# A change to a kernel

A Trainium2 kernel in Tile for eight cores. Each change is traced through the code before it is run; then its result is given, and at the end why.

## The inputs

From the reference program:

~~~python
D_MODEL = 1024
BATCH = 1
SEQ = 1024
DEPTH = 1
D_MIX = 2 * D_MODEL
D_SSM = D_MIX // 2
SSM_HEAD_DIM = 64
SSM_HEADS = D_SSM // SSM_HEAD_DIM
SSM_GROUPS = 2
SSM_HEADS_PER_GROUP = SSM_HEADS // SSM_GROUPS
D_STATE = 128
D_CONV = 5
CHUNK = 128
D_XBC = D_SSM + 2 * SSM_GROUPS * D_STATE
D_ATTN = D_MIX - D_SSM
ATTN_HEADS = 8
ATTN_HEAD_DIM = D_ATTN // ATTN_HEADS // 2
ATTN_V_DIM = 2 * ATTN_HEAD_DIM
Q_BLOCK = 128
D_IN_PROJ = D_SSM + D_XBC + 2 * SSM_HEADS + 4 * D_ATTN
ALPHA = (2.0 * DEPTH) ** 0.25
BETA = (8.0 * DEPTH) ** -0.25
LN_EPS = 1e-5
RMS_EPS = 1e-5
kernel_name = "hybrid_ssd_diffattn_deepnorm_encoder"
_first_inputs = setup_float32
_narrow_inputs = setup_float32
~~~

The reference program's inputs, by name, type and shape, before any split over the cores:

~~~text
x: bfloat16 [1, 1024, 1024]
ln_emb_g: bfloat16 [1024]
ln_emb_b: bfloat16 [1024]
w_in: bfloat16 [1, 1024, 6688]
conv_w: bfloat16 [1, 5, 1536]
conv_b: bfloat16 [1, 1536]
A_log_fwd: bfloat16 [1, 16]
A_log_bwd: bfloat16 [1, 16]
dt_bias_fwd: bfloat16 [1, 16]
dt_bias_bwd: bfloat16 [1, 16]
D_skip: bfloat16 [1, 16]
ssm_norm_g: bfloat16 [1, 1024]
lambda_q1: bfloat16 [1, 64]
lambda_k1: bfloat16 [1, 64]
lambda_q2: bfloat16 [1, 64]
lambda_k2: bfloat16 [1, 64]
subln_g: bfloat16 [1, 128]
w_out: bfloat16 [1, 2048, 1024]
ln_g: bfloat16 [1, 1024]
ln_b: bfloat16 [1, 1024]
~~~

## The kernel

This version passes the check below.

~~~python
import numpy as np
import ml_dtypes
import concourse.bass as bass
from concourse import mybir
from concourse.libnrt import PhysicalAddress, get_dma_mask_from_physical, logical_to_physical_core_id
AF = mybir.ActivationFunctionType
ALU = mybir.AluOpType
AX = mybir.AxisListType
BF = mybir.dt.bfloat16
F32 = mybir.dt.float32
ALLC = ("core_a", "core_b", "hbm")
GROUPS = [list(range(8))]
ALPHA = 2.0 ** 0.25
EPS = 1e-5
LAM_INIT = 0.8 - 0.6
GUARD = 3600.0
def input_shard_spec():
    return {
        "x": (None, ALLC, None),
        "A_log_fwd": (None, ALLC),
        "A_log_bwd": (None, ALLC),
        "dt_bias_fwd": (None, ALLC),
        "dt_bias_bwd": (None, ALLC),
        "D_skip": (None, ALLC),
    }
def _const_tables():
    pos = np.arange(1024)
    blk, off = pos // 128, pos % 128
    qrow = np.zeros((64, 1024), np.float32)
    for i in range(8):
        ind = (blk == i).astype(np.float32)
        qrow[i] = ind
        qrow[8 + i] = ind
        qrow[16 + i] = ind * off
    krow = np.zeros((8, 64, 1024), np.float32)
    dtile = np.zeros((8, 128, 256), np.float32)
    ar = np.arange(128)
    for h in range(8):
        slope = 2.0 ** -(h + 1)
        for i in range(8):
            s = np.sign(i - blk).astype(np.float32)
            krow[h, i] = -slope * s * 128 * (i - blk)
            krow[h, 8 + i] = slope * s * off
            krow[h, 16 + i] = -slope * s
        krow[h, 32:40] = 1.0
        dtile[h, :, 0:128] = -slope * np.abs(ar[:, None] - ar[None, :])
        dtile[h, :, 128:256] = np.exp(dtile[h, :, 0:128])
    up = (ar[:, None] <= ar[None, :]).astype(np.float32)
    lo = (ar[:, None] >= ar[None, :]).astype(np.float32)
    misc = np.concatenate([np.eye(128, dtype=np.float32), ((ar[:, None] % 32) == np.arange(8)[None, :]).astype(np.float32)], axis=1)
    b = ml_dtypes.bfloat16
    return qrow.astype(b), krow.astype(b), dtile.astype(b), misc.astype(b), np.concatenate([np.eye(128, dtype=np.float32), up, lo, np.ones((128, 128), np.float32)], axis=1)
def kernel(tc, ins, outs):
    nc = tc.nc
    out = outs[0]
    qrow_n, krow_n, dtile_n, misc_n, miscf_n = _const_tables()
    qrow_d = nc.inline_tensor(qrow_n, name="c_qrow")
    krow_d = nc.inline_tensor(krow_n, name="c_krow")
    dtile_d = nc.inline_tensor(dtile_n, name="c_dtile")
    misc_d = nc.inline_tensor(misc_n, name="c_misc")
    miscf_d = nc.inline_tensor(miscf_n, name="c_miscf")
    scr = nc.dram_tensor("scr_rows", [32, 128], F32)
    x, w_in, w_out = ins["x"], ins["w_in"], ins["w_out"]
    pid = nc.sync.partition_id()
    grp = pid // 4
    vpid = nc.vector.partition_id()
    import contextlib
    with contextlib.ExitStack() as st:
        pool = st.enter_context(tc.sbuf_pool(name="sb", bufs=1))
        wk = st.enter_context(tc.sbuf_pool(name="wk", bufs=2))
        pa = st.enter_context(tc.psum_pool(name="pa", bufs=2))
        pb = st.enter_context(tc.psum_pool(name="pb", bufs=4))
        st.enter_context(nc.allow_non_contiguous_dma(reason="column slices"))
        st.enter_context(nc.allow_low_precision(reason="bf16 kernel"))
        SHARE = {"tbc": "ga4", "res1": "g4a", "res2": "wxs", "res3": "ga5", "res0": "xt", "xac": "pT0", "M": "woB",  "xt": "xt", "E": "g8b", "sq2": "pT1", "us": "g2", "R0": "ga4", "R1": "ga5","R2":"ga6","R3":"ga7", "fin0": "hT0", "fin1": "hT1", "fin2": "hT2", "fin3": "hT3", "zt": "pT0", "hw": "g4a", "H0": "g4a", "H1": "wxs", "wbb": "g2c", "wcc": "g4b", "wqk": "g4c", "xe": "g4b", "usq": "g4c",
                 "bca": "g8", "rows": "g8", "dg": "g4d", "cbm": "g4d", "wtm": "g6", "yt": "g6", "cbr": "g4d", "xp": "g2", "u": "g2", "uT": "g2c", "xsT": "g2c", "yT": "g2c"}
        def T(name, shape, dt=BF):
            return pool.tile(shape, dt, name=name, tag=SHARE.get(name, name))
        def PA(dt=F32):
            return pa.tile([128, 1024], dt, name="psa", tag="A")
        def PB(shape, dt=F32):
            return pb.tile(shape, dt, name="psb", tag="B")
        ms = tc.manual_schedule()
        st.enter_context(ms)
        zt = T("zt", [128, 512])
        nc.vector.memset(zt[:], 0.0)
        epsc = T("epsc", [128, 1], F32)
        nc.vector.memset(epsc[:], EPS)
        dmy = T("dmy", [1, 8])
        nc.vector.memset(dmy[:, bass.ds(vpid, 1)], 0.0)
        hTs = [T("hT%d" % q, [128, 10, 2, 128]) for q in range(4)]
        hTr = [T("hTr%d" % q, [128, 2, 128]) for q in range(4)]
        for q in range(4):
            nc.gpsimd.memset(hTs[q][:, 0, :, 126:128], 0.0)
            nc.gpsimd.memset(hTs[q][:, 9, :, 0:2], 0.0)
        dts = T("dts", [128, 8, 4], F32)
        dtr = T("dtr", [128, 8, 4], F32)
        NCH = 4
        ch = [hTs[s][:, 1:9, :, :].rearrange("p r k t -> p r (k t)") for s in range(NCH)]
        cmh = tc.collective(replica_groups=GROUPS, shared_outs=list(ch) + [dtr[:]], sems=NCH + 1)
        cch = cmh.__enter__()
        nc.scalar.preload_act_table_set("natural_log_exp_and_others")
        xt = T("xt", [128, 1024])
        nc.sync.dma_start(out=xt[:, 0:512], in_=x[0, :, 0:512])
        nc.scalar.dma_start(out=xt[:, 512:1024], in_=x[0, :, 512:1024])
        cmisc = T("cmisc", [128, 136])
        nc.sync.dma_start(out=cmisc[:], in_=misc_d[:, :])
        smr = T("smr", [64, 128])
        nc.scalar.dma_start(out=smr[0:8, :], in_=ins["ln_emb_g"][:].rearrange("(k p) -> k p", p=128))
        nc.scalar.dma_start(out=smr[8:16, :], in_=ins["ln_emb_b"][:].rearrange("(k p) -> k p", p=128))
        ident, bmask = cmisc[:, 0:128], cmisc[:, 128:136]
        smc = T("smc", [32, 128])
        def wslice(col, n=128):
            return w_in[0, :, bass.ds(col, n)].rearrange("(k p) c -> p k c", p=128)
        wdt = T("wdt", [128, 8, 32])
        nc.scalar.dma_start(out=wdt[:], in_=w_in[0, :, 2560:2592].rearrange("(k p) c -> p k c", p=128))
        par = T("par", [128, 10])
        smb = T("smb", [1, 2, 128])
        wxs = T("wxs", [128, 8, 128])
        nc.sync.dma_start(out=wxs[:], in_=wslice(1024 + 128 * pid))
        wbb = T("wbb", [128, 8, 128])
        wcc = T("wcc", [128, 8, 128])
        nc.sync.dma_start(out=wbb[:], in_=wslice(2048 + 128 * grp))
        for j in range(2):
            nc.sync.dma_start(out=smc[5 + 5 * j:10 + 5 * j, :], in_=ins["conv_w"][0, :, bass.ds(1024 + 256 * j + 128 * grp, 128)])
        nc.sync.dma_start(out=smc[0:5, :], in_=ins["conv_w"][0, :, bass.ds(128 * pid, 128)])
        smx = T("smx", [1, 128])
        nc.sync.dma_start(out=smx[:], in_=ins["conv_b"][0:1, bass.ds(128 * pid, 128)])
        nc.sync.dma_start(out=smb[:], in_=ins["conv_b"][0:1, bass.ds(1024 + 128 * grp, 384)].rearrange("a (j c) -> a j c", c=128)[:, 0:3:2, :])
        neghalf = T("neghalf", [128, 8], F32)
        nc.gpsimd.memset(neghalf[:], -0.5)
        hrow = T("hrow", [1, 256])
        nc.gpsimd.memset(hrow[:], 0.5)
        va = T("va", [128, 8, 130])
        nc.gpsimd.memset(va[:, :, 128:130], 1.0)
        oq = T("oq", [128, 4])
        nc.gpsimd.memset(oq[:], 0.0)
        nc.gpsimd.memset(oq[:, 0:1], 1.0)
        nc.gpsimd.memset(oq[:, 3:4], 1.0)
        mx32 = T("mx32", [32, 32], F32)
        nc.gpsimd.memset(mx32[:], 0.0)
        xp = T("xp", [128, 1028])
        nc.gpsimd.memset(xp[:, 0:2], 0.0)
        nc.gpsimd.memset(xp[:, 1026:1028], 0.0)
        def rsqrt(dst, src, n, scale):
            tmp = wk.tile([128, n], F32, name="rs_t%d" % n)
            nc.vector.tensor_scalar(tmp[:], src, scale, EPS, op0=ALU.mult, op1=ALU.add)
            nc.gpsimd.tensor_tensor(dst, tmp[:], neghalf[:, 0:n], op=ALU.pow)
        def arsqrt(dst, src, scale):
            nc.scalar.activation(dst, src, AF.Ln, bias=epsc[:], scale=scale)
            nc.scalar.activation(dst, dst, AF.Exp, scale=-0.5)
        st1 = T("st1", [128, 2, 6], F32)
        mv1 = T("mv1", [128, 2], F32)
        rs1 = T("rs1", [128, 1], F32)
        for i in range(2):
            nc.vector.bn_stats(st1[:, i, :], xt[:, i * 512:(i + 1) * 512])
        nc.vector.bn_aggr(mv1[:], st1[:].rearrange("p a b -> p (a b)"))
        arsqrt(rs1[:], mv1[:, 1:2], 1.0)
        xn = T("xn", [128, 1024])
        pwm = PA()
        for i in range(10):
            nc.tensor.matmul(pwm[:, 0:512], lhsT=zt[:, 0:128], rhs=zt[:], start=True, stop=True)
        pgb = PA(BF)
        nc.tensor.transpose(pgb[:, 0:16], smr[0:16, :], ident[0:16, 0:16])
        gb = T("gb", [128, 16], F32)
        nc.scalar.copy(gb[:], pgb[:, 0:16])
        ptx = [PB([128, 256], BF) for q in range(4)]
        def ptk(k):
            return ptx[2 * (k // 4) + k % 2][:, (k % 4) // 2 * 128:(k % 4) // 2 * 128 + 128]
        for s in range(2):
            nc.vector.tensor_scalar(xn[:, s * 512:(s + 1) * 512], xt[:, s * 512:(s + 1) * 512], mv1[:, 0:1], rs1[:], op0=ALU.subtract, op1=ALU.mult)
        for k in range(8):
            nc.tensor.transpose(ptk(k), xn[:, k * 128:(k + 1) * 128], ident)
        for i in range(5):
            nc.tensor.matmul(pwm[:, 0:512], lhsT=zt[:, 0:128], rhs=zt[:], start=True, stop=True)
        for k in (0, 2, 4, 6):
            nc.vector.tensor_scalar(hTr[k // 2][:, k % 2, :], ptk(k), gb[:, k:k + 1], gb[:, 8 + k:9 + k], op0=ALU.mult, op1=ALU.add)
        for k in (1, 3, 5, 7):
            nc.scalar.activation(hTr[k // 2][:, k % 2, :], ptk(k), AF.Identity, bias=gb[:, 8 + k:9 + k], scale=gb[:, k:k + 1])
        for j, n in ((2, "dt_bias_fwd"), (3, "dt_bias_bwd"), (0, "A_log_fwd"), (1, "A_log_bwd"), (4, "D_skip")):
            nc.scalar.dma_start(out=par[:, 2 * j:2 * j + 2], in_=ins[n][0:1, :].to_broadcast([128, 2]))
        for s in range(NCH):
            n = cch.remote_dma_broadcast_einops(ch[s], hTr[s][:].rearrange("p k t -> p (k t)"), remote_sem=cch.sems[s], repeat="R p f -> S p R f")
            cch.wait_inc(cch.sems[s], n, acquire=[ch[s]])
        psd = PB([128, 32])
        for k in range(8):
            nc.tensor.matmul(psd[:], lhsT=hTr[k // 2][:, k % 2, :], rhs=wdt[:, k, :], start=(k == 0), stop=(k == 7))
        nc.vector.tensor_copy(dts[:].rearrange("p c (d h) -> p d c h", d=2), psd[:].rearrange("p (d c h) -> p d c h", d=2, c=8))
        n = cch.remote_dma_broadcast_einops(dtr[:], dts[:], remote_sem=cch.sems[NCH], rearrange="R p S f -> S p R f")
        cch.wait_inc(cch.sems[NCH], n, acquire=[dtr[:]])
        cmh.__exit__(None, None, None)
        for i in range(5):
            nc.tensor.matmul(pwm[:, 0:512], lhsT=zt[:, 0:128], rhs=zt[:], start=True, stop=True)
        psm = PB([128, 64], BF)
        nc.tensor.transpose(psm[:, 0:15], smc[0:15, :], ident[0:15, 0:15])
        cwh = T("cwh", [128, 16], F32)
        nc.scalar.mul(cwh[:, 0:15], psm[:, 0:15], 0.5)
        wqk = T("wqk", [128, 8, 256])
        wtm = T("wtm", [128, 8, 384])
        nc.gpsimd.tensor_copy(wcc[0:1, 0, 0:1], hTs[0][0:1, 1, 0, 0:1])
        dg = T("dg", [128, 3, 5, 128])
        for j in (1, 2):
            for k in range(5):
                nc.gpsimd.tensor_scalar(dg[:, j, k, :], ident, cwh[:, 5 * j + k:5 * j + k + 1], 1.0, op0=ALU.mult, op1=ALU.mult)
        nc.sync.dma_start(out=wcc[:], in_=wslice(2304 + 128 * grp))
        nc.sync.dma_start(out=wqk[:, :, 0:128], in_=wslice(2592 + 128 * pid))
        nc.sync.dma_start(out=wqk[:, :, 128:256], in_=wslice(3616 + 128 * pid))
        cmf = T("cmf", [128, 512], F32)
        nc.sync.dma_start(out=cmf[:], in_=miscf_d[:, :])
        identf, upf, lof, onesf = (cmf[:, i * 128:(i + 1) * 128] for i in range(4))
        nc.sync.dma_start(out=wtm[:, :, 0:128], in_=wslice(5664 + 128 * pid))
        nc.sync.dma_start(out=wtm[:, :, 128:256], in_=wslice(0 + 128 * pid))
        nc.sync.dma_start(out=wtm[:, :, 256:384], in_=wslice(4640 + 128 * pid))
        qa = [T("qa0", [128, 1024]), T("qa1", [128, 1024])]
        ka = [T("ka0", [128, 1024]), T("ka1", [128, 1024])]
        nc.sync.dma_start(out=qa[0][64:128, :], in_=qrow_d[:, :])
        nc.sync.dma_start(out=qa[1][0:64, :], in_=qrow_d[:, :])
        kr = krow_d[bass.ds(pid, 1), :, :].rearrange("a p c -> (a p) c")
        nc.sync.dma_start(out=ka[0][64:128, :], in_=kr)
        nc.sync.dma_start(out=ka[1][0:64, :], in_=kr)
        dtile = T("dtile", [128, 256])
        nc.sync.dma_start(out=dtile[:], in_=dtile_d[bass.ds(pid, 1), :, :].rearrange("a p c -> (a p) c"))
        def hrhs(k, half):
            return hTs[k // 2][:, 1 + 4 * half:5 + 4 * half, k % 2, :]
        w4 = vpid % 4
        hw = T("hw", [128, 8, 260])
        psx = PA()
        psbc = [PB([128, 260]) for j in range(2)]
        for s in range(4):
            ks = slice(2 * s, 2 * s + 2)
            for a in range(2):
                nc.vector.tensor_copy(hw[:, ks, 2 + a * 128:130 + a * 128], hTs[s][:, bass.ds(2 * w4 + 1 + a, 1), :, :].rearrange("p r k t -> p (r k) t"))
            nc.vector.tensor_copy(hw[:, ks, 0:2], hTs[s][:, bass.ds(2 * w4, 1), :, 126:128].rearrange("p r k t -> p (r k) t"))
            nc.vector.tensor_copy(hw[:, ks, 258:260], hTs[s][:, bass.ds(2 * w4 + 3, 1), :, 0:2].rearrange("p r k t -> p (r k) t"))
            for half in range(2):
                for k in range(2 * s, 2 * s + 2):
                    nc.tensor.matmul(psx[:, half * 512:(half + 1) * 512], lhsT=wxs[:, k, :], rhs=hrhs(k, half), start=(k == 0), stop=(k == 7))
            for k in range(2 * s, 2 * s + 2):
                nc.tensor.matmul(psbc[0][:], lhsT=wbb[:, k, :], rhs=hw[:, k, :], start=(k == 0), stop=(k == 7))
        psmx = PB([128, 2], BF)
        nc.tensor.transpose(psmx[:, 0:1], smx[:], ident[0:1, 0:1])
        nc.scalar.mul(cwh[:, 15:16], psmx[:, 0:1], 0.5)
        nc.scalar.copy(xp[:, 2:514], psx[:, 0:512])
        nc.scalar.copy(xp[:, 514:1026], psx[:, 512:1024])
        bcp = T("bcp", [128, 2, 260])
        bco = T("bco", [128, 2, 256])
        bca = T("bca", [128, 8, 512])
        bcT = T("bcT", [128, 4, 2, 256])
        vgrp = vpid // 4
        def BT(c):
            return bcT[:, c // 2, 0, (c % 2) * 128:(c % 2) * 128 + 128]
        def CT(c):
            return bcT[:, c // 2, 1, (c % 2) * 128:(c % 2) * 128 + 128]
        xtm = T("xtm", [128, 8, 128])
        btm = T("btm", [128, 8, 128])
        xsT = T("xsT", [128, 1024])
        pbc = {}
        def bconv(j):
            ps = PB([128, 256])
            for k in range(5):
                nc.tensor.matmul(ps[:], lhsT=dg[:, 1 + j, k, :], rhs=bcp[:, j, k:k + 256], start=(k == 0), stop=False)
            nc.tensor.matmul(ps[:], lhsT=smb[0:1, j, :], rhs=hrow[:], start=False, stop=True)
            pbc[j] = ps
        tbc = T("tbc", [128, 2, 256], F32)
        def bsilu(j):
            nc.scalar.activation(tbc[:, j, :], pbc[j][:], AF.Tanh)
            nc.vector.scalar_tensor_tensor(bco[:, j, :], in0=tbc[:, j, :], scalar=1.0, in1=pbc[j][:], op0=ALU.add, op1=ALU.mult)
        xac = T("xac", [128, 2, 1024], F32)
        def xconv(k):
            if k == 0:
                nc.vector.tensor_scalar(xac[:, 0, :], xp[:, 0:1024], cwh[:, 0:1], cwh[:, 15:16], op0=ALU.mult, op1=ALU.add)
            else:
                nc.vector.scalar_tensor_tensor(xac[:, 0, :], in0=xp[:, k:k + 1024], scalar=cwh[:, k:k + 1], in1=xac[:, 0, :], op0=ALU.mult, op1=ALU.add)
        def proj_half(ps, j, half, k0=0, k1=8):
            for k in range(k0, k1):
                nc.tensor.matmul(ps[:, 0:512], lhsT=wqk[:, k, j * 128:(j + 1) * 128], rhs=hrhs(k, half), start=(k == 0), stop=(k == 7))
        nc.vector.tensor_copy(bcp[:, 0, :], psbc[0][:])
        pfil = PB([128, 512])
        def filler(n):
            for i in range(n):
                nc.tensor.matmul(pfil[:], lhsT=wxs[:, 0, :], rhs=hrhs(0, 0), start=True, stop=True)
        filler(2)
        aneg = T("aneg", [128, 4], F32)
        parf = T("parf", [128, 2], F32)
        nc.scalar.activation(aneg[:], par[:, 0:4], AF.Exp)
        dtx = T("dtx", [128, 4, 8], F32)
        nc.vector.tensor_tensor(dtx[:], dtr[:].rearrange("p t j -> p j t"), par[:, 4:8].unsqueeze(2).to_broadcast([128, 4, 8]), op=ALU.add)
        dta_ = T("dtabs", [128, 32], F32)
        dtxf = dtx[:].rearrange("p a b -> p (a b)")
        nc.vector.scalar_tensor_tensor(dta_[:], in0=dtxf, scalar=-1.0, in1=dtxf, op0=ALU.mult, op1=ALU.max)
        nc.scalar.activation(dta_[:], dta_[:], AF.Exp, scale=-1.0)
        nc.scalar.activation(dta_[:], dta_[:], AF.Ln, bias=1.0)
        xconv(0)
        nc.vector.tensor_scalar(aneg[:], aneg[:], -1.0, None, op0=ALU.mult)
        dt = T("dt", [128, 4, 8], F32)
        dtf = dt[:].rearrange("p a b -> p (a b)")
        nc.vector.scalar_tensor_tensor(dtf, in0=dtxf, scalar=0.0, in1=dta_[:], op0=ALU.max, op1=ALU.add)
        dtA = T("dtA", [128, 4, 8], F32)
        nc.vector.tensor_tensor(dtA[:], dt[:], aneg[:].unsqueeze(2).to_broadcast([128, 4, 8]), op=ALU.mult)
        dtAf = dtA[:].rearrange("p a b -> p (a b)")
        lnd = T("lnd", [128, 32], F32)
        nc.vector.tensor_copy(parf[:], par[:, 8:10])
        nc.vector.tensor_scalar(lnd[:], dtf, 1e-30, None, op0=ALU.max)
        nc.scalar.activation(lnd[:], lnd[:], AF.Ln)
        nc.scalar.preload_act_table_set("exp_and_others")
        bconv(0)
        filler(1)
        for k in range(8):
            nc.tensor.matmul(psbc[1][:], lhsT=wcc[:, k, :], rhs=hw[:, k, :], start=(k == 0), stop=(k == 7))
        nc.vector.tensor_copy(bcp[:, 1, :], psbc[1][:])
        bsilu(0)
        sq2 = T("sq2", [128, 2, 1024])
        sqq, sqk = sq2[:, 0, :], sq2[:, 1, :]
        psq = [PA()]
        proj_half(psq[0], 0, 0)
        def qev(half, what):
            hs = slice(512 * half, 512 * half + 512)
            p_ = psq[half][:, 0:512]
            if what == 0:
                nc.scalar.mul(qa[0][0:64, hs], p_[0:64, :], 0.125)
            elif what == 1:
                nc.scalar.mul(qa[1][64:128, hs], p_[64:128, :], 0.125)
            else:
                nc.scalar.activation(sqq[:, hs], p_, AF.Square, scale=0.125)
        def kev(half, what):
            hs = slice(512 * half, 512 * half + 512)
            p_ = psk[half][:, 0:512]
            if what == 0:
                nc.scalar.activation(sqk[:, hs], p_, AF.Square)
            elif what == 1:
                nc.scalar.copy(ka[1][64:128, hs], p_[64:128, :])
            else:
                nc.scalar.copy(ka[0][0:64, hs], p_[0:64, :])
        qev(0, 0)
        qev(0, 1)
        xconv(1)
        ps = PB([128, 64])
        nc.tensor.matmul(ps[:, 0:16], lhsT=upf, rhs=dtAf[:, 0:16], start=True, stop=True)
        nc.tensor.matmul(ps[:, 16:32], lhsT=lof, rhs=dtAf[:, 16:32], start=True, stop=True)
        nc.tensor.matmul(ps[:, 32:64], lhsT=onesf, rhs=dtAf, start=True, stop=True)
        cs = T("cs", [128, 64], F32)
        nc.vector.tensor_copy(cs[:], ps[:])
        bconv(1)
        bsilu(1)
        qev(0, 2)
        with tc.collective(replica_groups=GROUPS, shared_outs=[bca[:]], sems=1) as cc:
            (r,) = cc.sems
            n = cc.remote_dma_broadcast_einops(bca[:], bco[:].rearrange("p a b -> p (a b)"), remote_sem=r, repeat="R p f -> S p R f")
            cc.wait_inc(r, n, acquire=[bca[:]])
        xconv(2)
        psq.append(PA())
        proj_half(psq[1], 0, 1, 0, 4)
        csT = PB([32, 128])
        nc.tensor.transpose(csT[:], cs[:, 0:32], identf)
        proj_half(psq[1], 0, 1, 4, 8)
        psk = [PA()]
        proj_half(psk[0], 1, 0)
        csr = T("csr", [32, 128], F32)
        nc.vector.tensor_copy(csr[:], csT[:])
        nc.sync.dma_start(out=scr[:, :], in_=csr[:])
        al = T("al", [128, 32], F32)
        nal = T("nal", [128, 32], F32)
        nc.vector.tensor_tensor(al[:], cs[:, 0:32], lnd[:], op=ALU.subtract)
        tmp32 = T("tmp32", [128, 32], F32)
        nc.vector.tensor_tensor(tmp32[:], cs[:, 32:64], al[:], op=ALU.subtract)
        ee = T("ee", [128, 96], F32)
        for w in range(3):
            qev(1, w)
        nc.scalar.activation(ee[:, 64:96], tmp32[:], AF.Exp)
        nc.scalar.activation(ee[:, 0:64], cs[:], AF.Exp)
        ee3 = ee[:].rearrange("p (a c) -> p a c", c=8)
        nc.vector.tensor_scalar(nal[:], al[:], -1.0, None, op0=ALU.mult)
        xconv(3)
        xconv(4)
        kev(0, 0)
        kev(0, 1)
        nc.scalar.activation(xac[:, 1, :], xac[:, 0, :], AF.Tanh)
        kev(0, 2)
        mneg = T("mneg", [128, 2, 128], F32)
        for d, m in enumerate((upf, lof)):
            nc.gpsimd.tensor_scalar(mneg[:, d, :], m, 1e30, -1e30, op0=ALU.mult, op1=ALU.add)
        M = T("M", [128, 4, 8, 128], F32)
        nc.vector.scalar_tensor_tensor(xsT[:], in0=xac[:, 1, :], scalar=1.0, in1=xac[:, 0, :], op0=ALU.add, op1=ALU.mult)
        nc.vector.tensor_copy(bcT[:].rearrange("p w a t -> p w (a t)"), bca[:, bass.ds(4 * vgrp, 4), :])
        psk.append(PA())
        proj_half(psk[1], 1, 1)
        R = [T("R%d" % j, [128, 8, 128], F32) for j in range(4)]
        scf = scr[:, :].rearrange("a b -> (a b)").unsqueeze(0)
        for j in range(4):
            nc.sync.dma_start(out=R[j][:].rearrange("p a b -> p (a b)"), in_=scf[:, j * 1024:(j + 1) * 1024].to_broadcast([128, 1024]))
        lqk = T("lqk", [128, 4, 64])
        for j, n in enumerate(("lambda_q1", "lambda_k1", "lambda_q2", "lambda_k2")):
            nc.sync.dma_start(out=lqk[:, j, :], in_=ins[n][0:1, :].to_broadcast([128, 64]))
        smg = T("smg", [16, 128])
        nc.sync.dma_start(out=smg[0:8, :], in_=ins["ssm_norm_g"][0, :].rearrange("(k p) -> k p", p=128))
        nc.sync.dma_start(out=smg[8:9, :], in_=ins["subln_g"][0:1, :])
        rows = T("rows", [128, 4, 1024])
        for j, n in enumerate(("ln_emb_g", "ln_emb_b")):
            nc.sync.dma_start(out=rows[:, j, :], in_=ins[n][:].unsqueeze(0).to_broadcast([128, 1024]))
        for j, n in enumerate(("ln_g", "ln_b")):
            nc.sync.dma_start(out=rows[:, 2 + j, :], in_=ins[n][0:1, :].to_broadcast([128, 1024]))
        E = T("E", [128, 32, 128])
        woA = T("woA", [128, 8, 1024])
        for j in range(2):
            nc.sync.dma_start(out=woA[:, 4 * j:4 * j + 4, :], in_=w_out[0, 512 * j:512 * (j + 1), :].rearrange("(k p) c -> p k c", p=128))
        for j4 in range(4):
            nc.gpsimd.tensor_tensor(M[:, j4], mneg[:, j4 // 2, :].unsqueeze(1).to_broadcast([128, 8, 128]),
                                    nal[:, 8 * j4:8 * j4 + 8].unsqueeze(2).to_broadcast([128, 8, 128]), op=ALU.add)
        def RM(j4):
            nc.gpsimd.tensor_tensor(R[j4][:], R[j4][:], M[:, j4], op=ALU.add)
        def EE(j4):
            nc.scalar.activation(E[:, 8 * j4:8 * j4 + 8, :], R[j4][:], AF.Exp)
        xe = T("xe", [128, 8, 2, 128])
        x4 = xtm[:].rearrange("p c (h q) -> p c h q", h=2)
        dId = T("dId", [128, 2, 128])
        def DI(h):
            nc.gpsimd.tensor_tensor(E[:, 8 * h:8 * h + 8, :], E[:, 8 * h:8 * h + 8, :], dId[:, h, :].unsqueeze(1).to_broadcast([128, 8, 128]), op=ALU.add)
        for w in range(3):
            kev(1, w)
        def EM(j4):
            nc.vector.tensor_tensor(E[:, 8 * j4:8 * j4 + 8, :], E[:, 8 * j4:8 * j4 + 8, :], cbr[:], op=ALU.mult)
        H = [T("H%d" % d, [128, 8, 128]) for d in range(2)]
        nc.gpsimd.memset(H[0][:, 0, :], 0.0)
        nc.gpsimd.memset(H[1][:, 7, :], 0.0)
        stps = [T("ss%d" % q, [128, 2, 256]) for q in range(4)]
        def ST(q):
            ps = PB([128, 2, 256])
            for c in range(2):
                nc.tensor.matmul(ps[:, c, :], lhsT=btm[:, 2 * q + c, :], rhs=xe[:, 2 * q + c, :, :].rearrange("p d f -> p (d f)"), start=True, stop=True)
            nc.scalar.copy(stps[q][:], ps[:])
        def HREC(k, d):
            src = (k - 1) if d == 0 else (8 - k)
            dst = k if d == 0 else (7 - k)
            eng = nc.vector
            for h in range(2):
                eng.scalar_tensor_tensor(
                    H[d][:, dst, h * 64:(h + 1) * 64], in0=H[d][:, src, h * 64:(h + 1) * 64],
                    scalar=ee3[:, 4 + 2 * d + h, src:src + 1],
                    in1=stps[src // 2][:, src % 2, d * 128 + h * 64:d * 128 + (h + 1) * 64], op0=ALU.mult, op1=ALU.add)
        gz = T("gz", [128, 8, 256])
        nlam = T("nlam", [128, 1], F32)
        fl = T("fl", [1, 1], mybir.dt.int32)
        mt = T("mt", [32, 32], F32)
        pst_ = {}
        th_ = [T("th%d" % i, [128, 256], F32) for i in range(2)]
        def TM(t, k0=0, k1=8):
            if k0 == 0:
                pst_[t] = PB([128, 384])
            ps = pst_[t]
            for k in range(k0, k1):
                nc.tensor.matmul(ps[:], lhsT=hTs[k // 2][:, 1 + t, k % 2, :], rhs=wtm[:, k, :], start=(k == 0), stop=(k == 7))
        def TME(t):
            ps = pst_[t]
            th = th_[t % 2]
            nc.scalar.activation(th[:], ps[:, 0:256], AF.Tanh, scale=0.5)
            nc.scalar.copy(va[:, t, 0:128], ps[:, 256:384])
        def TMG(t):
            ps = pst_[t]
            th = th_[t % 2]
            nc.vector.scalar_tensor_tensor(gz[:, t, :], in0=th[:], scalar=1.0, in1=ps[:, 0:256], op0=ALU.add, op1=ALU.mult)
        TM(0)
        TME(0)
        ps = PB([128, 1024], BF)
        for c in range(8):
            nc.tensor.transpose(ps[:, c * 128:(c + 1) * 128], xsT[:, c * 128:(c + 1) * 128], ident)
        nc.vector.tensor_copy(xtm[:].rearrange("p c f -> p (c f)"), ps[:])
        psn = PB([128, 256])
        for t in range(8):
            nc.tensor.matmul(psn[:, t:t + 1], lhsT=sqq[:, t * 128:(t + 1) * 128], rhs=va[:, 0, 128:129], start=True, stop=True)
        for t in range(8):
            nc.tensor.matmul(psn[:, 8 + t:9 + t], lhsT=sqk[:, t * 128:(t + 1) * 128], rhs=va[:, 0, 128:129], start=True, stop=True)
        mx2 = T("mx2", [128, 2], F32)
        nc.vector.tensor_reduce(mx2[:], psn[:, 0:16].rearrange("p (a t) -> p a t", a=2), axis=AX.X, op=ALU.max)
        TMG(0)
        def XE(d, h):
            s2 = ee3[:, 8 + 2 * d + h, :].unsqueeze(2).to_broadcast([128, 8, 64])
            (nc.vector if d else nc.gpsimd).tensor_tensor(xe[:, :, d, h * 64:(h + 1) * 64], x4[:, :, h, :], s2, op=ALU.mult)
        woB = T("woB", [128, 8, 1024])
        for j in range(2):
            nc.sync.dma_start(out=woB[:, 4 * j:4 * j + 4, :], in_=w_out[0, 1024 + 512 * j:1024 + 512 * (j + 1), :].rearrange("(k p) c -> p k c", p=128))
        XE(0, 0)
        XE(0, 1)
        RM(0)
        TM(1, 0, 4)
        psm2 = psn[0:2, 128:256]
        nc.tensor.transpose(psm2, mx2[:], identf)
        TM(1, 4, 8)
        nc.vector.tensor_reduce(mx32[0:2, 0:1], psm2, axis=AX.X, op=ALU.max)
        nc.vector.transpose(mt[:], mx32[:])
        nc.vector.tensor_scalar(fl[:], mt[0:1, 0:1], mt[0:1, 1:2], GUARD, op0=ALU.mult, op1=ALU.is_gt)
        XE(1, 0)
        for j4 in (1, 2, 3):
            RM(j4)
        for h in range(2):
            nc.gpsimd.tensor_scalar(dId[:, h, :], ident, parf[:, h:h + 1], 1.0, op0=ALU.mult, op1=ALU.mult)
        TME(1)
        TMG(1)
        psbt = PB([128, 1024], BF)
        for c in range(8):
            nc.tensor.transpose(psbt[:, c * 128:(c + 1) * 128], BT(c), ident)
        cbr = T("cbr", [128, 8, 128])
        for q in range(2):
            ps = PB([128, 4, 128])
            for c in range(4):
                nc.tensor.matmul(ps[:, c, :], lhsT=BT(4 * q + c), rhs=CT(4 * q + c), start=True, stop=True)
            nc.scalar.copy(cbr[:, 4 * q:4 * q + 4, :], ps[:])
        rv = nc.values_load(fl[0:1, 0:1], engines=[mybir.EngineType.PE, mybir.EngineType.DVE], min_val=0, max_val=1, skip_runtime_bounds_check_because="flag is 0 or 1")
        mxc = T("mxc", [128, 128], F32)
        mrow = T("mrow", [128, 128])
        with tc.If(rv > 0):
            nc.vector.memset(mxc[:], 0.0)
            for r_, base in ((0, 96), (1, 32)):
                for i in range(8):
                    ps = PA()
                    for half in range(2):
                        nc.tensor.matmul(ps[:, half * 512:(half + 1) * 512], lhsT=qa[r_][:, i * 128:(i + 1) * 128], rhs=ka[r_][:, half * 512:(half + 1) * 512], start=True, stop=True)
                    nc.tensor.matmul(ps[:, i * 128:(i + 1) * 128], lhsT=ident, rhs=dtile[:, 0:128], start=False, stop=True, skip_group_check=True)
                    nc.vector.tensor_reduce(mxc[:, base + i:base + i + 1], ps[:], axis=AX.X, op=ALU.max)
            ps = PB([128, 128])
            nc.tensor.transpose(ps[:], mxc[:], identf)
            nc.vector.tensor_scalar(mrow[:], ps[:], -1.0, None, op0=ALU.mult)
            for r_, base in ((0, 96), (1, 32)):
                nc.vector.tensor_tensor(qa[r_][base:base + 8, :].rearrange("p (b t) -> p b t", b=8),
                                        mrow[base:base + 8, :].unsqueeze(1).to_broadcast([8, 8, 128]),
                                        bmask[base:base + 8, :].unsqueeze(2).to_broadcast([8, 8, 128]), op=ALU.mult)
        nc.vector.tensor_copy(btm[:].rearrange("p c f -> p (c f)"), psbt[:])
        XE(1, 1)
        pT = [T("pT%d" % h_, [128, 8, 2, 512]) for h_ in range(2)]
        def S(half, J):
            ps = PA()
            for r_ in range(2):
                o_ = ps[:, r_ * 512:(r_ + 1) * 512]
                nc.tensor.matmul(o_, lhsT=ka[r_][:, J * 128:(J + 1) * 128], rhs=qa[r_][:, half * 512:(half + 1) * 512], start=True, stop=True)
            nc.scalar.activation(pT[half][:, J, :, :].rearrange("p a b -> p (a b)"), ps[:], AF.Exp)
        def SD(half, J):
            jj = J % 4
            blk = pT[half][:, J, :, jj * 128:(jj + 1) * 128]
            nc.vector.tensor_tensor(blk, blk, dtile[:, 128:256].unsqueeze(1).to_broadcast([128, 2, 128]), op=ALU.mult)
        o_all = T("o_all", [128, 8, 128])
        ssq = T("ssq", [128, 8], F32)
        rs_o = T("rs_o", [128, 8], F32)
        ya = T("ya", [128, 8, 128])
        av_ = {}
        def AVM(i, r_):
            half, ii = i // 4, i % 4
            if r_ == 0:
                av_[i] = PB([128, 2, 256])
            ps = av_[i]
            for J in range(8):
                nc.tensor.matmul(ps[:, r_, 0:129], lhsT=pT[half][:, J, r_, ii * 128:(ii + 1) * 128], rhs=va[:, J, 0:129], start=(J == 0), stop=(J == 7))
        def AV(i):
            AVM(i, 0)
            AVM(i, 1)
            AVE(i)
        def AVE(i):
            ps = av_[i]
            rr = wk.tile([128, 2], F32, name="rr")
            nc.vector.reciprocal(rr[:], ps[:, :, 128])
            t1 = wk.tile([128, 128], F32, name="t1")
            if True:
                nc.vector.tensor_scalar(t1[:], ps[:, 1, 0:128], rr[:, 1:2], nlam[:], op0=ALU.mult, op1=ALU.mult)
            nc.vector.scalar_tensor_tensor(o_all[:, i, :], in0=ps[:, 0, 0:128], scalar=rr[:, 0:1], in1=t1[:], op0=ALU.mult, op1=ALU.add)
        def AVS(i):
            sq = wk.tile([128, 128], BF, name="sq")
            nc.scalar.activation(sq[:], o_all[:, i, :], AF.Square, accum_out=ssq[:, i:i + 1])
        def YA(i0, i1):
            for i in range(i0, i1):
                nc.vector.scalar_tensor_tensor(ya[:, i, :], in0=o_all[:, i, :], scalar=rs_o[:, i:i + 1], in1=gz[:, i, 0:128], op0=ALU.mult, op1=ALU.mult)
        def YAP0(i0, i1):
            nc.gpsimd.tensor_tensor(ya[:, i0:i1, :], o_all[:, i0:i1, :], gz[:, i0:i1, 0:128], op=ALU.mult)
        def YAP1(i0, i1):
            for i in range(i0, i1):
                nc.gpsimd.tensor_scalar(ya[:, i, :], ya[:, i, :], rs_o[:, i:i + 1], 1.0, op0=ALU.mult, op1=ALU.mult)
        yt = T("yt", [128, 8, 2, 128])
        def YOFF(q):
            ps = PB([128, 2, 4, 64])
            for c in range(2):
                cc_ = 2 * q + c
                for d in range(2):
                    nc.tensor.matmul(ps[:, c, 2 * d:2 * d + 2, :].rearrange("p a b -> p (a b)"), lhsT=CT(cc_), rhs=H[d][:, cc_, :], start=True, stop=True)
            for c in range(2):
                cc_ = 2 * q + c
                nc.vector.tensor_tensor(yt[:, cc_, :, :].rearrange("p d (h f) -> p (d h) f", h=2), ps[:, c, :, :],
                                        ee3[:, 0:4, cc_].unsqueeze(2).to_broadcast([128, 4, 64]), op=ALU.mult)
        u = T("u", [128, 8, 128])
        def YD(q):
            ps = PB([128, 4, 128])
            sl = slice(4 * q, 4 * q + 4)
            nc.tensor.matmul(ps[:], lhsT=ident, rhs=yt[:, sl, 0, :], start=True, stop=False, skip_group_check=True)
            for c in range(4):
                cc_ = 4 * q + c
                for d in range(2):
                    for h in range(2):
                        nc.tensor.matmul(ps[:, c, h * 64:(h + 1) * 64], lhsT=E[:, (2 * d + h) * 8 + cc_, :], rhs=xtm[:, cc_, h * 64:(h + 1) * 64], start=False, stop=(c == 3 and d == 1 and h == 1), skip_group_check=True)
            nc.vector.tensor_tensor(u[:, sl, :], ps[:], gz[:, sl, 128:256], op=ALU.mult)
        hres = T("hres", [128, 1024], F32)
        usq = T("usq", [128, 8, 128])
        us = T("us", [128, 8, 128])
        S(0, 0)
        TM(2)
        TME(2)
        ST(0)
        ST(3)
        TMG(2)
        SD(0, 0)
        HREC(1, 0)
        HREC(1, 1)
        EE(0)
        TM(3)
        TME(3)
        ST(1)
        ST(2)
        TMG(3)
        HREC(2, 0)
        HREC(2, 1)
        HREC(3, 0)
        HREC(3, 1)
        lm = T("lm", [128, 2, 64], F32)
        nc.vector.tensor_tensor(lm[:], lqk[:, 0:4:2, :], lqk[:, 1:4:2, :], op=ALU.mult)
        lsum = T("lsum", [128, 2], F32)
        nc.vector.tensor_reduce(lsum[:], lm[:], axis=AX.X, op=ALU.add)
        S(0, 1)
        EE(1)
        TM(4)
        TME(4)
        HREC(4, 0)
        HREC(4, 1)
        TMG(4)
        SD(0, 1)
        EM(0)
        DI(0)
        S(0, 2)
        TM(5)
        TME(5)
        HREC(5, 0)
        HREC(5, 1)
        TMG(5)
        SD(0, 2)
        EM(1)
        DI(1)
        HREC(6, 0)
        HREC(6, 1)
        S(0, 3)
        TM(6)
        TME(6)
        HREC(7, 0)
        HREC(7, 1)
        TMG(6)
        SD(0, 3)
        nc.scalar.activation(lsum[:], lsum[:], AF.Exp)
        S(0, 4)
        EE(2)
        TM(7)
        TME(7)
        TMG(7)
        nc.vector.tensor_tensor(nlam[:], lsum[:, 1:2], lsum[:, 0:1], op=ALU.subtract)
        nc.vector.tensor_scalar(nlam[:], nlam[:], -LAM_INIT, None, op0=ALU.add)
        S(0, 5)
        YOFF(0)
        S(0, 6)
        YOFF(1)
        YOFF(2)
        S(0, 7)
        EE(3)
        YOFF(3)
        EM(2)
        psg = PB([128, 16], BF)
        nc.tensor.transpose(psg[:, 0:9], smg[0:9, :], ident[0:9, 0:9])
        for q in range(2):
            nc.gpsimd.tensor_tensor(yt[:, 4 * q:4 * q + 4, 0, :], yt[:, 4 * q:4 * q + 4, 0, :], yt[:, 4 * q:4 * q + 4, 1, :], op=ALU.add)
        gsf = T("gsf", [128, 9], F32)
        nc.vector.tensor_scalar(gsf[:, 0:8], psg[:, 0:8], 0.5, None, op0=ALU.mult)
        nc.vector.tensor_scalar(gsf[:, 8:9], psg[:, 8:9], 0.5 * (1.0 - LAM_INIT), None, op0=ALU.mult)
        nc.gpsimd.tensor_tensor(hres[:], xn[:], rows[:, 0, :], op=ALU.mult)
        nc.gpsimd.tensor_tensor(hres[:], hres[:], rows[:, 1, :], op=ALU.add)
        nc.gpsimd.tensor_scalar(hres[:], hres[:], ALPHA, 1.0, op0=ALU.mult, op1=ALU.mult)
        uT = T("uT", [128, 8, 128])
        uR = T("uR", [128, 8, 128])
        S(1, 4)
        for J in range(8):
            if J < 7:
                S(1, (J + 5) % 8)
            if J == 0:
                EM(3)
            if J in (2, 4):
                AVS(J // 2 - 1)
            AVM(J // 2, J % 2)
            if J == 2:
                YD(0)
            if J == 3:
                YD(1)
            if J < 4:
                SD(1, J + 4)
            if J % 2:
                AVE(J // 2)
            if J == 4:
                pst = PB([128, 1024], BF)
                for c in range(8):
                    nc.tensor.transpose(pst[:, c * 128:(c + 1) * 128], u[:, c, :], ident)
                nc.vector.tensor_copy(uT[:].rearrange("p c f -> p (c f)"), pst[:])
                with tc.collective(replica_groups=GROUPS, shared_outs=[uR[:]], sems=1) as cc:
                    (r,) = cc.sems
                    n = cc.remote_dma_broadcast_einops(uR[:], uT[:], remote_sem=r, rearrange="R p S f -> S p R f")
                    cc.wait_inc(r, n, acquire=[uR[:]])
            if J == 4:
                rsqrt(rs_o[:, 0:2], ssq[:, 0:2], 2, 1.0 / 128)
                YAP0(0, 2)
                YAP1(0, 2)
            if J == 5:
                nc.gpsimd.tensor_tensor(usq[:], uR[:], uR[:], op=ALU.mult)
        for j in range(8):
            nc.vector.tensor_scalar(us[:, j, :], uR[:, j, :], gsf[:, j:j + 1], None, op0=ALU.mult)
        nc.scalar.preload_act_table_set("natural_log_exp_and_others")
        AVS(2)
        AVS(3)
        arsqrt(rs_o[:, 2:4], ssq[:, 2:4], 1.0 / 128)
        YAP0(2, 4)
        YAP1(2, 4)
        psy = [PB([128, 512], BF) for q in range(2)]
        yT = T("yT", [128, 8, 128])
        for i in range(4, 8):
            AVM(i, 0)
            AVM(i, 1)
            AVE(i)
            AVS(i)
            if i == 6:
                arsqrt(rs_o[:, 6:7], ssq[:, 6:7], 1.0 / 128)
            if i == 5:
                arsqrt(rs_o[:, 4:6], ssq[:, 4:6], 1.0 / 128)
                YAP0(4, 6)
                YAP1(4, 6)
        psr = PB([128, 2])
        for g in range(2):
            for j in range(4):
                nc.tensor.matmul(psr[:, g:g + 1], lhsT=usq[:, 4 * g + j, :], rhs=va[:, 0, 128:129], start=(j == 0), stop=(j == 3))
        for c in range(4):
            nc.tensor.transpose(psy[0][:, c * 128:(c + 1) * 128], ya[:, c, :], ident)
        arsqrt(rs_o[:, 7:8], ssq[:, 7:8], 1.0 / 128)
        rs_u = T("rs_u", [128, 2], F32)
        arsqrt(rs_u[:], psr[:], 1.0 / 2048)
        nc.vector.tensor_scalar(yT[:, 0:4, :].rearrange("p c f -> p (c f)"), psy[0][:], gsf[:, 8:9], None, op0=ALU.mult)
        YA(6, 8)
        def SSMOUT(g):
            ps = PA()
            for hf in range(2):
                for j in range(4):
                    nc.tensor.matmul(ps[:, hf * 512:(hf + 1) * 512], lhsT=us[:, 4 * g + j, :], rhs=woA[:, 4 * g + j, hf * 512:(hf + 1) * 512], start=(j == 0), stop=(j == 3))
            return ps
        pg0 = SSMOUT(0)
        for c in range(4, 8):
            nc.tensor.transpose(psy[1][:, (c - 4) * 128:(c - 3) * 128], ya[:, c, :], ident)
        nc.vector.tensor_scalar(yT[:, 4:8, :].rearrange("p c f -> p (c f)"), psy[1][:], gsf[:, 8:9], None, op0=ALU.mult)
        yR = T("yR", [128, 8, 128])
        with tc.collective(replica_groups=GROUPS, shared_outs=[yR[:]], sems=1) as cc:
            (r,) = cc.sems
            n = cc.remote_dma_broadcast_einops(yR[:], yT[:], remote_sem=r, rearrange="R p S f -> S p R f")
            cc.wait_inc(r, n, acquire=[yR[:]])
        pg1 = SSMOUT(1)
        for g, ps in ((0, pg0), (1, pg1)):
            nc.vector.scalar_tensor_tensor(hres[:], in0=ps[:], scalar=rs_u[:, g:g + 1], in1=hres[:], op0=ALU.mult, op1=ALU.add)
        st2 = T("st2", [128, 8, 6], F32)
        def out_piece(c0, c1):
            ps = PB([128, 512])
            cs_ = slice(c0, c1)
            for j in range(8):
                nc.tensor.matmul(ps[:, 0:c1 - c0], lhsT=yR[:, j, :], rhs=woB[:, j, cs_], start=(j == 0), stop=(j == 7))
            nc.vector.tensor_tensor(hres[:, cs_], ps[:, 0:c1 - c0], hres[:, cs_], op=ALU.add)
            for q in range(c0 // 128, c1 // 128):
                nc.vector.bn_stats(st2[:, q, :], hres[:, 128 * q:128 * q + 128])
        for c0, c1 in ((0, 256), (256, 512), (512, 768), (768, 896), (896, 1024)):
            out_piece(c0, c1)
        mv2 = T("mv2", [128, 2], F32)
        rs2 = T("rs2", [128, 1], F32)
        nc.vector.bn_aggr(mv2[:], st2[:].rearrange("p a b -> p (a b)"))
        arsqrt(rs2[:], mv2[:, 1:2], 1.0)
        res = [T("res%d" % h, [128, 256]) for h in range(4)]
        fin = [T("fin%d" % h, [128, 8, 256]) for h in range(4)]
        nb = T("nb", [128, 1], F32)
        g2, b2 = rows[:, 2, :], rows[:, 3, :]
        sl = [slice(256 * q, 256 * q + 256) for q in range(4)]
        def lng(q):
            nc.vector.scalar_tensor_tensor(hres[:, sl[q]], in0=hres[:, sl[q]], scalar=mv2[:, 0:1], in1=g2[:, sl[q]], op0=ALU.subtract, op1=ALU.mult)
        def lnb(q):
            nc.vector.scalar_tensor_tensor(res[q][:], in0=hres[:, sl[q]], scalar=rs2[:], in1=b2[:, sl[q]], op0=ALU.mult, op1=ALU.add)
        lng(0)
        lnb(0)
        nc.vector.scalar_tensor_tensor(nb[:], in0=mv2[:, 0:1], scalar=-1.0, in1=rs2[:], op0=ALU.mult, op1=ALU.mult)
        for q in (2, 3):
            nc.scalar.activation(res[q][:], hres[:, sl[q]], AF.Identity, bias=nb[:], scale=rs2[:])
        lng(1)
        lnb(1)
        for q in (2, 3):
            nc.vector.tensor_tensor(res[q][:], res[q][:], g2[:, sl[q]], op=ALU.mult)
            nc.vector.tensor_tensor(res[q][:], res[q][:], b2[:, sl[q]], op=ALU.add)
        with tc.collective(replica_groups=GROUPS, shared_outs=[f[:] for f in fin], sems=4) as cc:
            for arm in tc.SwitchCoreId([mybir.EngineType.Pool], n=128):
                rank = arm.logical % 8
                dst = logical_to_physical_core_id(arm.logical - rank, arm.node_id_4, trn_type="TRN2")
                pad = PhysicalAddress.from_phys(dst, node_id=arm.node_id_4)
                mask = get_dma_mask_from_physical(int(arm) % 128, dst)
                if rank != 0:
                    for h in range(4):
                        cc.remote_dma(fin[h][:, rank, :], res[h][:], remote_sem=cc.sems[h], pid=pad.pnc, routing_id=pad.rid, dma_engine_mask=mask)
                else:
                    cc.wait_entry_barrier(synchronizes=[f[:] for f in fin])
                    for h in range(4):
                        tot = 0
                        for r in range(1, 8):
                            src = logical_to_physical_core_id(arm.logical + r, arm.node_id_4, trn_type="TRN2")
                            tot += get_dma_mask_from_physical(src, dst).bit_count()
                        cc.wait_inc(cc.sems[h], tot, acquire=[fin[h][:]])
        orr = out[0, :, :].rearrange("(t p) d -> p t d", p=128)
        with tc.If(pid == 0):
            def own(h):
                nc.sync.dma_start(out=orr[:, 0, sl[h]], in_=res[h][:])
            def rest(h):
                nc.sync.dma_start(out=orr[:, 1:8, sl[h]], in_=fin[h][:, 1:8, :])
            own(0)
            own(1)
            rest(0)
            own(2)
            own(3)
            rest(1)
            rest(2)
            rest(3)
~~~

## The check

Each version is built for the chip and then run in the instruction-level simulator with its race detector on. The run must end, and the outputs must be finite and agree with the reference within bounds. A version can fail by a data race, a semaphore race, a deadlock, NaN or inf, wrong values, a read of memory that it has not written, or a refusal by the build. The simulator fills memory that was never written with NaN and refuses most reads of bytes that still belong to an earlier tile. Tile gives a tile its slot at its first write; tiles of one tag take their slots in the order in which the code first writes them, while other ready work may be reordered; a deadlock over slots is found when the kernel is built. The race detector takes semaphore waits and drains, with what follows from them, as order. Queue order serves between TensorE's matmuls and transposes, except in the row-tile case below; on another engine it does not order a compute instruction's write after an earlier compute instruction's read, whatever the distance. It also counts as data races, when nothing orders them, two engines on one PSUM bank and 32-partition quadrant, reads included; two matmuls from different row tiles of one tiling mode into one bank and quadrant; and two Pool instructions in which different Q7 cores both read or both write the same 16 partitions, the cores being counted from each operand's start partition. A wait on an engine's compute instruction covers its earlier compute instructions. Most reads of SBUF or PSUM bytes last written under another tensor's name are refused, padding included.

## Change 1, to the kernel above

~~~diff
--- before.py
+++ after.py
@@ -391,9 +391,9 @@
         lqk = T("lqk", [128, 4, 64])
         for j, n in enumerate(("lambda_q1", "lambda_k1", "lambda_q2", "lambda_k2")):
             nc.sync.dma_start(out=lqk[:, j, :], in_=ins[n][0:1, :].to_broadcast([128, 64]))
-        smg = T("smg", [16, 128])
-        nc.sync.dma_start(out=smg[0:8, :], in_=ins["ssm_norm_g"][0, :].rearrange("(k p) -> k p", p=128))
-        nc.sync.dma_start(out=smg[8:9, :], in_=ins["subln_g"][0:1, :])
+        smg = T("smg", [2, 128])
+        nc.sync.dma_start(out=smg[0:1, :], in_=ins["ssm_norm_g"][0:1, bass.ds(128 * pid, 128)])
+        nc.sync.dma_start(out=smg[1:2, :], in_=ins["subln_g"][0:1, :])
         rows = T("rows", [128, 4, 1024])
         for j, n in enumerate(("ln_emb_g", "ln_emb_b")):
             nc.sync.dma_start(out=rows[:, j, :], in_=ins[n][:].unsqueeze(0).to_broadcast([128, 1024]))
@@ -595,7 +595,11 @@
             nc.vector.tensor_tensor(u[:, sl, :], ps[:], gz[:, sl, 128:256], op=ALU.mult)
         hres = T("hres", [128, 1024], F32)
         usq = T("usq", [128, 8, 128])
-        us = T("us", [128, 8, 128])
+        usum = T("usum", [128, 8], F32)
+        def USQ(q):
+            nc.gpsimd.tensor_tensor(usq[:, 4 * q:4 * q + 4, :], u[:, 4 * q:4 * q + 4, :], u[:, 4 * q:4 * q + 4, :], op=ALU.mult)
+        def USR(q):
+            nc.vector.tensor_reduce(usum[:, 4 * q:4 * q + 4], usq[:, 4 * q:4 * q + 4, :], axis=AX.X, op=ALU.add)
         S(0, 0)
         TM(2)
         TME(2)
@@ -632,6 +636,7 @@
         S(0, 2)
         TM(5)
         TME(5)
+        EE(2)
         HREC(5, 0)
         HREC(5, 1)
         TMG(5)
@@ -643,13 +648,13 @@
         S(0, 3)
         TM(6)
         TME(6)
+        EE(3)
         HREC(7, 0)
         HREC(7, 1)
         TMG(6)
         SD(0, 3)
         nc.scalar.activation(lsum[:], lsum[:], AF.Exp)
         S(0, 4)
-        EE(2)
         TM(7)
         TME(7)
         TMG(7)
@@ -661,21 +666,17 @@
         YOFF(1)
         YOFF(2)
         S(0, 7)
-        EE(3)
         YOFF(3)
         EM(2)
         psg = PB([128, 16], BF)
-        nc.tensor.transpose(psg[:, 0:9], smg[0:9, :], ident[0:9, 0:9])
+        nc.tensor.transpose(psg[:, 0:2], smg[0:2, :], ident[0:2, 0:2])
         for q in range(2):
             nc.gpsimd.tensor_tensor(yt[:, 4 * q:4 * q + 4, 0, :], yt[:, 4 * q:4 * q + 4, 0, :], yt[:, 4 * q:4 * q + 4, 1, :], op=ALU.add)
-        gsf = T("gsf", [128, 9], F32)
-        nc.vector.tensor_scalar(gsf[:, 0:8], psg[:, 0:8], 0.5, None, op0=ALU.mult)
-        nc.vector.tensor_scalar(gsf[:, 8:9], psg[:, 8:9], 0.5 * (1.0 - LAM_INIT), None, op0=ALU.mult)
-        nc.gpsimd.tensor_tensor(hres[:], xn[:], rows[:, 0, :], op=ALU.mult)
-        nc.gpsimd.tensor_tensor(hres[:], hres[:], rows[:, 1, :], op=ALU.add)
-        nc.gpsimd.tensor_scalar(hres[:], hres[:], ALPHA, 1.0, op0=ALU.mult, op1=ALU.mult)
-        uT = T("uT", [128, 8, 128])
-        uR = T("uR", [128, 8, 128])
+        gsf = T("gsf", [128, 2], F32)
+        nc.vector.tensor_scalar(gsf[:, 0:1], psg[:, 0:1], 0.5, None, op0=ALU.mult)
+        nc.vector.tensor_scalar(gsf[:, 1:2], psg[:, 1:2], 0.5 * (1.0 - LAM_INIT), None, op0=ALU.mult)
+        uT = T("uT", [128, 8, 130])
+        uR = T("uR", [128, 8, 130])
         S(1, 4)
         for J in range(8):
             if J < 7:
@@ -687,8 +688,10 @@
             AVM(J // 2, J % 2)
             if J == 2:
                 YD(0)
+                USQ(0)
             if J == 3:
                 YD(1)
+                USQ(1)
             if J < 4:
                 SD(1, J + 4)
             if J % 2:
@@ -697,7 +700,11 @@
                 pst = PB([128, 1024], BF)
                 for c in range(8):
                     nc.tensor.transpose(pst[:, c * 128:(c + 1) * 128], u[:, c, :], ident)
-                nc.vector.tensor_copy(uT[:].rearrange("p c f -> p (c f)"), pst[:])
+                USR(0)
+                nc.vector.tensor_scalar(uT[:, :, 0:128], pst[:].rearrange("p (c f) -> p c f", f=128), gsf[:, 0:1], None, op0=ALU.mult)
+                USR(1)
+                nc.vector.tensor_copy(uT[:, :, 128:129], usum[:].unsqueeze(2))
+                nc.vector.tensor_tensor(uT[:, :, 129:130], usum[:].unsqueeze(2), uT[:, :, 128:129], op=ALU.subtract)
                 with tc.collective(replica_groups=GROUPS, shared_outs=[uR[:]], sems=1) as cc:
                     (r,) = cc.sems
                     n = cc.remote_dma_broadcast_einops(uR[:], uT[:], remote_sem=r, rearrange="R p S f -> S p R f")
@@ -706,16 +713,18 @@
                 rsqrt(rs_o[:, 0:2], ssq[:, 0:2], 2, 1.0 / 128)
                 YAP0(0, 2)
                 YAP1(0, 2)
-            if J == 5:
-                nc.gpsimd.tensor_tensor(usq[:], uR[:], uR[:], op=ALU.mult)
-        for j in range(8):
-            nc.vector.tensor_scalar(us[:, j, :], uR[:, j, :], gsf[:, j:j + 1], None, op0=ALU.mult)
+        nc.gpsimd.tensor_tensor(hres[:], xn[:], rows[:, 0, :], op=ALU.mult)
+        nc.gpsimd.tensor_tensor(hres[:], hres[:], rows[:, 1, :], op=ALU.add)
+        nc.gpsimd.tensor_scalar(hres[:], hres[:], ALPHA, 1.0, op0=ALU.mult, op1=ALU.mult)
         nc.scalar.preload_act_table_set("natural_log_exp_and_others")
         AVS(2)
         AVS(3)
         arsqrt(rs_o[:, 2:4], ssq[:, 2:4], 1.0 / 128)
         YAP0(2, 4)
         YAP1(2, 4)
+        rs_u = T("rs_u", [128, 2], F32)
+        nc.vector.tensor_reduce(rs_u[:], uR[:, :, 128:130].rearrange("p (g j) a -> p g j a", g=2), axis=AX.XY, op=ALU.add)
+        arsqrt(rs_u[:], rs_u[:], 1.0 / 2048)
         psy = [PB([128, 512], BF) for q in range(2)]
         yT = T("yT", [128, 8, 128])
         for i in range(4, 8):
@@ -729,27 +738,21 @@
                 arsqrt(rs_o[:, 4:6], ssq[:, 4:6], 1.0 / 128)
                 YAP0(4, 6)
                 YAP1(4, 6)
-        psr = PB([128, 2])
-        for g in range(2):
-            for j in range(4):
-                nc.tensor.matmul(psr[:, g:g + 1], lhsT=usq[:, 4 * g + j, :], rhs=va[:, 0, 128:129], start=(j == 0), stop=(j == 3))
         for c in range(4):
             nc.tensor.transpose(psy[0][:, c * 128:(c + 1) * 128], ya[:, c, :], ident)
         arsqrt(rs_o[:, 7:8], ssq[:, 7:8], 1.0 / 128)
-        rs_u = T("rs_u", [128, 2], F32)
-        arsqrt(rs_u[:], psr[:], 1.0 / 2048)
-        nc.vector.tensor_scalar(yT[:, 0:4, :].rearrange("p c f -> p (c f)"), psy[0][:], gsf[:, 8:9], None, op0=ALU.mult)
+        nc.vector.tensor_scalar(yT[:, 0:4, :].rearrange("p c f -> p (c f)"), psy[0][:], gsf[:, 1:2], None, op0=ALU.mult)
         YA(6, 8)
         def SSMOUT(g):
             ps = PA()
             for hf in range(2):
                 for j in range(4):
-                    nc.tensor.matmul(ps[:, hf * 512:(hf + 1) * 512], lhsT=us[:, 4 * g + j, :], rhs=woA[:, 4 * g + j, hf * 512:(hf + 1) * 512], start=(j == 0), stop=(j == 3))
+                    nc.tensor.matmul(ps[:, hf * 512:(hf + 1) * 512], lhsT=uR[:, 4 * g + j, 0:128], rhs=woA[:, 4 * g + j, hf * 512:(hf + 1) * 512], start=(j == 0), stop=(j == 3))
             return ps
         pg0 = SSMOUT(0)
         for c in range(4, 8):
             nc.tensor.transpose(psy[1][:, (c - 4) * 128:(c - 3) * 128], ya[:, c, :], ident)
-        nc.vector.tensor_scalar(yT[:, 4:8, :].rearrange("p c f -> p (c f)"), psy[1][:], gsf[:, 8:9], None, op0=ALU.mult)
+        nc.vector.tensor_scalar(yT[:, 4:8, :].rearrange("p c f -> p (c f)"), psy[1][:], gsf[:, 1:2], None, op0=ALU.mult)
         yR = T("yR", [128, 8, 128])
         with tc.collective(replica_groups=GROUPS, shared_outs=[yR[:]], sems=1) as cc:
             (r,) = cc.sems
~~~

### Trace

1. Hunks in order.
   - `smg` becomes `[2, 128]`, with two sync DMAs, one at offset `128 * pid`.
   - `us` goes; `usum` `[128, 8]` F32, `USQ` (Pool) and `USR` (Vector) appear; `usq` (tag `g4c`) gets a new writer.
   - `EE(2)` and `EE(3)` move up to after `TME(5)` and `TME(6)`.
   - The `psg` transpose shrinks to 2 columns and `gsf` to `[128, 2]`. The three `hres` Pool lines move below the J loop. `uT` and `uR` become `[128, 8, 130]`.
   - `USQ` runs at J = 2 and 3. At J = 4 come `USR`, a scaled evacuation of `pst`, and columns 128 and 129 of `uT`.
   - The Pool square of `uR` and the `us` scaling go; `rs_u` comes from a reduce of `uR`.
   - `psr` (pool tag B) and its matmuls go; `gsf[:, 8:9]` becomes `gsf[:, 1:2]`; `SSMOUT` reads `uR[:, 4 * g + j, 0:128]`.

2. Gain row. `smg[0:1, :]` takes `ssm_norm_g[0:1, bass.ds(128 * pid, 128)]`. Core 0 reads 0..127, core 3 reads 384..511, core 7 reads 896..1023, inside the 1024 that the old `(k p)` view with 8 rows implied. The issuing queue is sync, and `pid` is sync's own id. Both rows of `smg` are written before the transpose reads `smg[0:2, :]`. `ident[0:2, 0:2]` matches, and `psg[:, 0:2]` holds two bf16 slots in one aligned word; the Trainium skill's PSUM page says a 2-byte transpose writes such pairs, so the even count is clean. `gsf[:, 0:1]` is the halved gain of this core's 128 features and `gsf[:, 1:2]` the scaled subln gain. All readers of column 8 were changed.

3. Does the gain land on the right axis? `pst` holds `u[:, c, :]` transposed, so its partition is the local feature. `gsf[:, 0:1]` is per feature, so the multiply in `nc.vector.tensor_scalar(uT[:, :, 0:128], ...)` is right. Before, receiver block j was scaled by `gsf[:, j:j + 1]`; block R in `uR` comes from core R, whose gain row is `128 * R`. The same product results, rounded once to bf16. Values agree.

4. The sum column. `u[:, c, f]` has token on the partition, chunk c and feature f. `USR(0)` reduces `usq[:, 0:4, :]` over f into `usum[:, 0:4]`, `USR(1)` into `usum[:, 4:8]`. So `usum[p, c]` is the square sum for token p of chunk c. The collective sends `uT[:, S, :]` to core S, landing in `uR[:, R, :]`. Thus `uR[p, R, 128]` is core R's sum for the receiver's token p, although columns 0..127 have feature on the partition. The reduce gives `rs_u[p, g]` over j = 0..3, blocks 0..3 for g = 0 and 4..7 for g = 1, the same groups as `usq[:, 4 * g + j, :]` before. Column 129 carries `usum - bf16(usum)`, so the high and low parts add back to nearly F32. The sum uses unscaled `u`, as the removed square of the unscaled `uR` did, and the factor 1/2048 stays. The norm is unchanged.

5. Are all bytes of `uT` and `uR` written under their names? Each chunk has columns 0:128 from `tensor_scalar`, 128:129 from the copy and 129:130 from the subtract: 130 of 130. The broadcast fills R = 0, 3 and 7 alike, 260 bytes per partition each. `cc.wait_inc(r, n, acquire=[uR[:]])` uses the returned `n`, so no constant goes stale. The subtract reads the column the copy just wrote on the same engine; the Trainium skill's VectorE page warns that the drain does not make that safe, but Tile tracks the overlap and emits the wait. Closed.

6. Slots. Tag `g2c` is first written by `wbb`, `xsT`, `uT`, `yT`. `xsT` is last read by the transposes into `xtm`, well before J = 4. `yT` waits for `uT`'s send, which does not need `yT`. Tag `g4c` holds `wqk` then `usq`; the last `wqk` read is `proj_half(psk[1], 1, 1)`, long before `USQ(0)` at J = 2. Tag `g2` loses its third tile. Growth is 32 bytes each for `uT`'s slot, `uR` and `usum`, less a smaller `gsf`; the sum is skipped.

7. Can the new order stall? Before the send, Vector has `USR(0)`, waiting for Pool's `USQ(0)`, which waits for `YD(0)`'s write of `u`, earlier on Vector. Pool ahead of it holds `DI` and the `yt` adds, whose producers `EM(0)`, `EM(1)` and `YOFF` are all issued earlier. No cycle appears within a core. Across cores, the `rs_u` reduce blocks Vector until all eight sends arrive, and each core's send depends only on earlier work. Scalar's `arsqrt(rs_u[:], rs_u[:], ...)` waits behind it, while `AVE(4)` follows the reduce on Vector and does not need Scalar. Closed.

8. Tag B without `psr`. First writes run av4, av5, av6, av7, `psy[0]`, `psy[1]`, then the pieces. With 4 slots, `psy[0]` takes the slot of av4, freed by `AVE(4)`, and `psy[1]` that of av5. Neither release depends on `psy`. Among the waits that went with `psr` was its own read by `arsqrt`, now replaced by `rs_u`.

9. `EE(2)` and `EE(3)` moved. They read `R[2]` and `R[3]`, finished by `RM(2)` and `RM(3)` on Pool, which precede `DI(0)` in Pool's code order. They write `E[:, 16:24]` and `E[:, 24:32]`, read by `EM(2)` and `EM(3)` later. `EM(0)`, `DI(0)`, `EM(1)` and `DI(1)` touch blocks 0..15 only. The `natural_log_exp_and_others` preload still comes afterwards. No overlap.

10. `hres` moved. Its inputs `xn` and `rows` live on; `rows` is read to the end of the kernel. The first Vector access to `hres` follows `pg1`, and Tile waits on the Pool result. Pool's neighbours `YAP1(0, 2)` and `YAP0(2, 4)` touch `ya`, and all operands start at partition 0, so each Q7 core stays on its own partitions.

11. Operand legality. `USQ` is all SBUF, so Pool never touches PSUM. The reduce has partition plus three free dims, two reduced by `AX.XY`, with an F32 output. `lhsT=uR[:, 4 * g + j, 0:128]` is unit step, starting at a multiple of 260 bytes, aligned for bf16. `uT[:, :, 129:130]` is an SBUF write at a 2-byte multiple, which the skill's SBUF page allows. `arsqrt` in place on `rs_u` runs after the ln/exp table preload.

12. Weighing: no step left a fault. The riskiest new access is the read of `uR[:, :, 128:130]` as token-partitioned sums in a feature-partitioned tile; the `USR` reduce, the full 130-column writes and the `acquire` on `uR` close it. What remains is builder acceptance of the 130-wide broadcast and the `AX.XY` reduce. The forecast is that the version passes.

Verdict before the run: it passes the check (chance of passing: 85 in 100).

### Result

The version passed the check.

## Why change 1 passed

A near version produced NaN or inf:

~~~text
concourse.bass_interp.WorkerFailure: Worker process crashed during simulation: 1 (exit code 1), 2 (exit code 1), 3 (exit code 1), 4 (exit code 1), 5 (exit code 1), 8 (exit code 1)
Worker 1 raised bass_rust.NonfiniteError: uT_935 has 1 nan elements, 0.006009615384615385%
(The other workers' errors are in this exception's `raised`, and on stderr.)
~~~

From that version to this one:

~~~diff
--- before.py
+++ after.py
@@ -704,5 +704,6 @@
                 nc.vector.tensor_scalar(uT[:, :, 0:128], pst[:].rearrange("p (c f) -> p c f", f=128), gsf[:, 0:1], None, op0=ALU.mult)
                 USR(1)
-                nc.vector.tensor_copy(uT[:, :, 128:130].bitcast(F32), usum[:].unsqueeze(2))
+                nc.vector.tensor_copy(uT[:, :, 128:129], usum[:].unsqueeze(2))
+                nc.vector.tensor_tensor(uT[:, :, 129:130], usum[:].unsqueeze(2), uT[:, :, 128:129], op=ALU.subtract)
                 with tc.collective(replica_groups=GROUPS, shared_outs=[uR[:]], sems=1) as cc:
                     (r,) = cc.sems
@@ -723,5 +724,5 @@
         YAP1(2, 4)
         rs_u = T("rs_u", [128, 2], F32)
-        nc.vector.tensor_reduce(rs_u[:], uR[:, :, 128:130].bitcast(F32).rearrange("p (g j) a -> p g (j a)", g=2), axis=AX.X, op=ALU.add)
+        nc.vector.tensor_reduce(rs_u[:], uR[:, :, 128:130].rearrange("p (g j) a -> p g j a", g=2), axis=AX.XY, op=ALU.add)
         arsqrt(rs_u[:], rs_u[:], 1.0 / 2048)
         psy = [PB([128, 512], BF) for q in range(2)]
~~~

The easiest place to break was carrying an F32 square sum inside the bf16 tile `uT`. The near version wrote `uT[:, :, 128:130].bitcast(F32)`, so each sum's raw bits filled two bf16 slots. The low 16 bits of an arbitrary F32 are mantissa bits. Read as bf16, they are NaN or inf whenever the eight exponent bits are all ones.

The message fits: `uT_935 has 1 nan elements`, and 0.006009615384615385% is 1 in 16640, which is 128 × 130, the size of one destination's slice `uT[:, S, :]`. The place is likely the broadcast's read of that slice in its declared dtype; the message names the tensor, not the instruction. The finiteness rule comes from the message and the stated check.

This version stores two real bf16 numbers: `tensor_copy(uT[:, :, 128:129], usum...)` and the remainder `usum` minus that column. For finite sums both are finite. The receiver adds both with `AX.XY` over `"p (g j) a -> p g j a"`, so most of the precision lost in the first rounding returns.

The rest holds: all 130 columns are written, `acquire=[uR[:]]` orders the reduce after the arrivals, and the per-feature gain is applied before the send, while `usum` comes from unscaled `u`. Whether the bitcast form would do harm on a chip: not run.

The trace in hindsight. Step 4 decided it: it showed that the two columns add back to the sum and that the groups match; step 5 closed the coverage of 130 columns. The trace did not reach the danger that the near run shows, raw F32 bits read as bf16; it judged the values in the high and low columns only for accuracy. Step 12 named token-partitioned sums as the riskiest access, which is sound but not where the near version broke. The pass settles its open doubt: the build took the 130-wide broadcast and the `AX.XY` reduce. No step rested on a left-out line.

To carry over. When a change packs F32 values into spare columns of a bf16 tile that is then sent, check whether each half is a finite bf16 number by itself; a high part and a remainder are, raw bitcast halves need not be.
